# A change to a kernel

A Trainium2 kernel in raw Bass. Each change is traced through the code before it is run; then its result is given, and at the end why.

## The inputs

From the reference program:

~~~python
D_MODEL = 1024
BATCH = 1
SEQ = 256
DEPTH = 1
HEAD_DIM = 64
DIL_GROUPS = ((128, 1), (512, 4), (2048, 16))
DIL_HEADS = 4
DIL_WIDTH = len(DIL_GROUPS) * DIL_HEADS * HEAD_DIM
DIL_OUT = DIL_HEADS * HEAD_DIM
SWA_Q_HEADS = 16
SWA_KV_HEADS = 2
SWA_REP = SWA_Q_HEADS // SWA_KV_HEADS
SWA_WINDOW = 128
SWA_Q_WIDTH = SWA_Q_HEADS * HEAD_DIM
SWA_KV_WIDTH = SWA_KV_HEADS * HEAD_DIM
N_ALIBI_HEADS = SWA_Q_HEADS + len(DIL_GROUPS) * DIL_HEADS
ATTN_BLOCK = 128
SPLIT_SIZES = (DIL_WIDTH, DIL_WIDTH, DIL_WIDTH, SWA_Q_WIDTH, SWA_KV_WIDTH, SWA_KV_WIDTH, D_MODEL, D_MODEL)
SPLIT_POINTS = tuple(sum(SPLIT_SIZES[:i + 1]) for i in range(len(SPLIT_SIZES) - 1))
IN_COLS = sum(SPLIT_SIZES)
N_EXPERTS = 32
TOP_K = 4
D_FF = 1024
SWIGLU_LIMIT = 7.0
SWIGLU_ALPHA = 1.702
MOE_BLOCK = 128
LN_EPS = 1e-5
DEEPNORM_ALPHA = (2 * DEPTH) ** 0.25
DEEPNORM_BETA = (8 * DEPTH) ** -0.25
NEG_INF = -1e30
DEPTH_2 = 2
GRID_W = 64
CTX_LEN = 256
N_MIXERS = 2
CHUNK = 128
A_HEADS = 8
def setup_inputs(seed=0):
    out = dict(first_inputs(seed))
    for name, value in second_inputs(seed + 1).items():
        if name != "x":
            out[name + "_2"] = value
    return out
def setup_inputs(seed=0):
    import zlib
    import numpy as np
    out = dict(_drawn_inputs(seed))
    spreads = {}
    factors = {'sinks': 4.695,
     'b_gate': 6.561,
     'b_up': 8.0,
     'b_down': 4.538,
     'ctx_2': 4.363,
     'c_ctx_2': 5.753,
     'b_mod_2': 4.662,
     'a_norm_g_2': 27.799,
     'a_norm_b_2': 30.034,
     'a_b_s_2': 35.668,
     'b_w_gate_2': 4.322,
     'b_gate_bias_2': 8.0,
     'b_gn_g_2': 64.0}
    for name, (base, spread) in spreads.items():
        noise = np.random.default_rng([zlib.crc32(name.encode()), seed]).standard_normal(out[name].shape)
        drawn = base * np.exp(spread * noise) if base else spread * noise
        out[name] = __import__('jax').numpy.asarray(drawn.astype(out[name].dtype))
    for name, factor in factors.items():
        out[name] = (out[name] * factor).astype(out[name].dtype)
    return out
~~~

## The kernel

This version passes the check below. Parts that the changes do not touch are left out, as marked.

~~~python
from contextlib import ExitStack
import numpy as np
import concourse.bass as bass
from concourse import mybir
F32 = mybir.dt.float32
U32 = mybir.dt.uint32
I32 = mybir.dt.int32
ALU = mybir.AluOpType
ACT = mybir.ActivationFunctionType
AX = mybir.AxisListType
P = 128
D = 1024
KT = D // P
T = 256
TT = T // P
# ... lines 16 to 29 left out
ALPHA2 = 4.0 ** 0.25
SHIFT1, SCALE1, GATE1, SHIFT2, SCALE2, GATE2 = range(6)
PH, PK, NKEY = 8, 16, 128
GH, DK, DV, RANK, TAU = 4, 128, 256, 16, 16.0
# ... lines 34 to 36 left out
NSLOT = 6
# ... lines 38 to 48 left out
            def _(sp):
                for name in names:
                    sp.sem_clear(self.sems[name])
# ... lines 52 to 54 left out
    def up(self, ins, name, by=1):
# ... lines 56 to 58 left out
class Chain:
    def __init__(self, marks, eng, name):
        self.marks, self.eng, self.name = marks, eng, name
    def __call__(self, ins, name=None):
        name = name or self.name
        value = self.marks.up(ins, name)
        self.eng.wait_ge(self.marks(name), value)
# ... lines 66 to 68 left out
    def plan(self, names, banks):
        table = {}
        for i, name in enumerate(names):
            bank = banks[i % len(banks)]
            table[name] = (bank, self.used[bank])
            self.used[bank] += 1
        return table
    def wait_free(self, pe, where):
        bank, nth = where
        if nth:
            pe.wait_ge(self.marks(f"bank_free{bank}"), nth)
    def fill(self, ins, where):
        ins.then_inc(self.marks(f"bank_full{where[0]}"), 1)
    def wait_full(self, eng, where):
        eng.wait_ge(self.marks(f"bank_full{where[0]}"), where[1] + 1)
    def free(self, ins, where):
        ins.then_inc(self.marks(f"bank_free{where[0]}"), 1)
    def free_chained(self, eng, ins, where):
        ins.then_inc(self.marks(f"bank_free{where[0]}"), 1)
        eng.wait_ge(self.marks(f"bank_free{where[0]}"), where[1] + 1)
# ... lines 89 to 92 left out
        for n, (name, _, _) in enumerate(chunks):
# ... lines 94 to 104 left out
    def wait(self, pe, name, i=0):
        n = self.at[name] + i
        pe.wait_ge(self.marks(f"chunk_in{n % NSLOT}"), 16 * (n // NSLOT + 1))
        return self.mem[:, n % NSLOT, :].rearrange("p (k j) -> p k j", k=KT)
    def used(self, ins, name, i=0):
        ins.then_inc(self.marks(f"chunk_used{(self.at[name] + i) % NSLOT}"), 1)
def products(nc, out, pairs):
    for i, (lhs, rhs) in enumerate(pairs):
        last = nc.tensor.matmul(out, lhs, rhs, start=i == 0, stop=i == len(pairs) - 1)
    return last
# ... lines 115 to 118 left out
        self.ring = sb("ring", [P, NSLOT, SLOT])
        self.arena = sb("arena", [P, 16384])
        self.H = sb("H", [P, 4, D])
        self.X = sb("X", [P, 4, D])
# ... lines 123 to 130 left out
        self.count = sb("count", [1, 2], I32)
        self.norms, self.rows_sent = 0, 0
        self.ps = ctx.enter_context(nc.psum_tensor("ps", [P, 8, 512], F32))
    def const(self, name):
        a, n = CONST_AT[name]
        return self.consts[:, a:a + n]
    def part(self, start, *dims):
        size = int(np.prod(dims))
        flat = self.arena[:, start:start + size]
        names = "abcd"[:len(dims)]
        if len(dims) == 1:
            return flat
        return flat.rearrange(f"p ({' '.join(names)}) -> p {' '.join(names)}",
                              **{n: d for n, d in zip(names, dims)})
# ... lines 145 to 166 left out
    for block, (at, nk) in enumerate(((0, 128), (128, 256))):
# ... lines 168 to 170 left out
        for kind, s in enumerate(seen):
            out[:, kind, at:at + nk] = np.where(s, -d, FAR)
    return out
def attention(nc, d, m, M, banks, ring):
# ... lines 175 to 179 left out
    tmp = m.part(15360, 2, T)
    rows = m.H[:, :, :].rearrange("p a b -> p (a b)")
# ... lines 182 to 186 left out
    X = m.X
    ident = m.const("ident")
# ... lines 189 to 198 left out
    bias = m.part(15872, 512)
# ... lines 200 to 202 left out
    mods = banks.plan([("mod", i) for i in range(n_mod)], [7])
    gm = banks.plan([("m", i) for i in range(KT)], [0, 1, 2, 3])
    gx = banks.plan([("x", i) for i in range(4)], [4, 5, 6, 7])
    with nc.Block() as block:
        @block.gpsimd
        def _(pool):
            for i in range(n_mod):
                pool.wait_ge(M("mod_staged"), i + 1)
                for g in range(4):
                    col = (4 * (i % (n_mod // 2)) + g) * 512
                    pool.dma_start(d["mod"][i // (n_mod // 2), :, col:col + 512], stage[32 * g:32 * g + 2, i % 2, :])\
                        .then_inc(M(f"mod_out{i % 2}"), 16)
            for i in range(2):
                pool.wait_ge(M(f"mod_out{i}"), 64 * (n_mod // 2))
        @block.sync
        def _(sp):
            sp.dma_start(xT, d["xT"]).then_inc(M("xT_in"), 16)
            ring.load(sp, 2)
            sp.dma_start(m.consts[:, :], d["consts"]).then_inc(M("consts_in"), 16)
            sp.dma_start(dist, d["dist"]).then_inc(M("dist_in"), 16)
            sp.dma_start(sinks, d["sinks"].to_broadcast([P, 16])).then_inc(M("dist_in"), 16)
            sp.dma_start(c, d["c"]).then_inc(M("c_in"), 16)
            sp.dma_start(bias[0:4 * n_mod, :], d["b_mod"]).then_inc(M("c_in"), 16)
            sp.dma_start(X[:, 0:TT, :], d["x"].rearrange("(t p) c -> p t c", p=P)).then_inc(M("x_in"), 16)
            ring.load(sp, ring.upto("w_out", 2))
# ... lines 228 to 447 left out
        def _(dve):
# ... lines 449 to 508 left out
            for i in range(KT):
                where = gm["m", i]
                banks.wait_full(dve, where)
                ins = nc.vector.tensor_tensor(tmp, m.ps[:, where[0], :].rearrange("p (a b) -> p a b", a=2), both[:, :, i, :], ALU.mult)
# ... lines 513 to 516 left out
            for i in range(4):
                half, t = i // 2, i % 2
# ... lines 519 to 521 left out
                ins = nc.vector.scalar_tensor_tensor(out=part, in0=part, scalar=ALPHA1, in1=m.ps[:, where[0], :], op0=ALU.mult, op1=ALU.add)
# ... lines 523 to 527 left out
def norm_dve(nc, dve, step, m, M, x, n, out=None):
    out = x if out is None else out
    width = x.shape[-1]
    pieces = max(1, width // 512)
    for i in range(pieces):
        piece = x[:, i * 512:(i + 1) * 512] if pieces > 1 else x
        step(nc.vector.bn_stats(m.stats[:, 16 + 6 * i:22 + 6 * i], piece))
    step(nc.vector.bn_aggr(stat(m, "mv"), m.stats[:, 16:16 + 6 * pieces]))
    step(nc.vector.tensor_scalar(stat(m, "var"), m.stats[:, 29:30], EPS, None, ALU.add), "variance_ready")
    dve.wait_ge(M("std_ready"), n)
    step(nc.vector.reciprocal(stat(m, "rstd"), stat(m, "std")))
    step(nc.vector.tensor_scalar(out, x, m.stats[:, 28:29], stat(m, "rstd"), ALU.subtract, ALU.mult))
def norm_act(nc, act, m, M, n):
    act.wait_ge(M("variance_ready"), n)
# ... lines 542 to 551 stand in the diff
# ... lines 552 to 575 left out
        self.hT = m.part(2048, 4, 2, SLOTS)
# ... lines 577 to 580 left out
    n0 = m.norms
# ... lines 582 to 586 left out
        def _(sp):
            load_rows(sp, M, m, [d["lns"][i:i + 1, :] for i in range(4)])
            for dst, src in ((x.router, d["router_w"]), (x.router_b[0:1, :], d["router_b"]), (x.b_gate[0:NE, :], d["b_gate"]),
                             (x.b_up[0:NE, :], d["b_up"]), (x.b_down[0:NE, :], d["b_down"])):
                sp.dma_start(dst, src).then_inc(M("router_in"), 16)
            ring.load(sp, ring.at["moe"] + NSLOT)
            sp.dma_start(m.X[:, 2:4, :], d["ctx"].rearrange("(t p) c -> p t c", p=P)).then_inc(M("ctx_in"), 16)
            sp.wait_ge(M("ctx_in"), 16)
# ... lines 595 to 629 left out
        def _(act):
            for t in range(TT):
                norm_act(nc, act, m, M, n0 + t + 1)
            for i in range(4):
                t, half = i // 2, i % 2
                where = turn["t", i]
                banks.wait_full(act, where)
                ins = nc.scalar.activation(x.yT[:, 4 * half:4 * half + 4, t * P:(t + 1) * P],
                                           m.ps[:, where[0], :].rearrange("p (k c) -> p k c", k=4), ACT.Copy)
                banks.free_chained(act, ins, where)
                act.sem_inc(M("yT_ready"), 1)
            for t in range(TT):
                act.wait_ge(M("top_ready"), t + 1)
                nc.scalar.activation(x.exp[:, 0:TOPK], x.exp[:, 0:TOPK], ACT.Exp).then_inc(M("top_exp"), 1)
# ... lines 644 to 692 left out
def moe(nc, d, m, M, banks, ring):
# ... lines 694 to 698 left out
    n0 = m.norms
# ... lines 700 to 705 left out
    def at(p, e, base=0):
# ... lines 707 to 711 left out
    def picked(p, e, base=0):
        return e + base if p == 0 else (p - 1) * (NE + 1) + e + base
    def overflow(eng, body):
        count = eng.value_load(m.count[0:1, 0:1], min_val=0, max_val=T)
# ... lines 716 to 718 left out
    with nc.Block() as block:
# ... lines 720 to 796 left out
                        last = nc.tensor.transpose(m.ps[:, 6, j * P:(j + 1) * P], x.h[:, j * P:(j + 1) * P], m.const("ident"))
# ... lines 798 to 802 left out
                        last = nc.tensor.matmul(m.ps[:, 4, t * P:(t + 1) * P], x.weigh[:, t, :], m.const("ident"), start=True, stop=True)
# ... lines 804 to 841 left out
        def _(dve):
# ... lines 843 to 851 left out
                nc.vector.tensor_copy(x.select[0:NE, :], m.const("ident")[0:NE, bass.ds(e, 1)].to_broadcast([NE, SLOTS]))\
# ... lines 853 to 891 left out
            for t in range(TT):
                X = m.X[:, t, :]
# ... lines 894 to 898 left out
def mod_row(d, layer, stream, which):
    return d["mod"][layer, stream:stream + 1, which * D:(which + 1) * D]
def modulate(nc, d, m, M, banks, ring, layer, scale, shift, tiles):
    hT = m.part(0, KT, tiles * P)
    plan = banks.plan([(t, n) for t in range(tiles) for n in range(2)], list(range(8)))
    base = M.n.get("h_ready_now", 0)
    with nc.Block() as block:
        @block.sync
        def _(sp):
            load_rows(sp, M, m, [mod_row(d, layer, s, w) for s in range(tiles // 2) for w in (scale, shift)])
            if (layer, scale) == (1, SCALE1):
                ring.load(sp, ring.at["b_w_in"] + NSLOT)
        @block.vector
        def _(dve):
# ... lines 913 to 976 stand in the diff
    u = m.part(4096, tiles, D)
    v = m.part(8192, tiles, D)
    w_s = m.H[:, 0, :].rearrange("p (h c) -> p h c", h=8)
# ... lines 980 to 996 stand in the diff
            for n in range(4):
                w = ring.wait(pe, "a_w_in", n)
# ... lines 999 to 1003 left out
                pe.wait_ge(M(f"bank_full{where[0]}"), where[1] + 1)
                pe.sem_inc(M(f"chunk_used{(ring.at['a_w_in'] + n) % NSLOT}"), 1)
# ... lines 1006 to 1016 left out
            for t in range(tiles):
                pe.wait_ge(M("gated_ready"), t + 1)
                for n in range(2):
                    where = turned[t, n]
                    banks.wait_free(pe, where)
                    for k in range(4):
                        c = (4 * n + k) * P
# ... lines 1024 to 1038 stand in the diff
                where = z[n, t]
# ... lines 1040 to 1051 left out
            for t in range(tiles):
                for n in range(2):
                    where = turned[t, n]
                    banks.wait_full(act, where)
                    ins = nc.scalar.activation(hT[:, 4 * n:4 * n + 4, t * P:(t + 1) * P],
# ... lines 1057 to 1066 stand in the diff
                V = v[:, t, :]
                norm_dve(nc, dve, step, m, M, V, n0 + t + 1)
                step(nc.vector.tensor_tensor(V, V, row(m, 0), ALU.mult))
                step(nc.vector.tensor_tensor(V, V, row(m, 1), ALU.add), "v_normed")
            for t in range(tiles):
                dve.wait_ge(M("z_ready"), 3 * tiles + t + 1)
                for n in range(2):
                    where = mixed[t, n]
                    banks.wait_full(dve, where)
                    half = slice(n * 512, (n + 1) * 512)
                    bias = b_s[:, 4 * n:4 * n + 4].rearrange("p (h c) -> p h c", c=1).to_broadcast([P, 4, P])
                    ins = nc.vector.tensor_tensor(tmp[:, half].rearrange("p (h c) -> p h c", h=4),
# ... lines 1079 to 1094 stand in the diff
    groups = [(t, p, i) for t in range(tiles) for i in range(2) for p in range(2)]
    sc = banks.plan(groups, [4, 5, 6, 7])
    L = f"_{layer}"
    with nc.Block() as block:
        @block.sync
        def _(sp):
            sp.dma_start(keys, d["keys"][layer]).then_inc(M("keys_in"), 16)
            ring.load(sp, ring.at[f"w_q{layer}"] + 2 + NSLOT - FREE_SLOTS)
        @block.tensor
        def _(pe):
            for h in range(PH):
                if h % 4 == 0:
                    w = ring.wait(pe, f"w_q{layer}", h // 4)
# ... lines 1108 to 1127 left out
        def _(act):
            for h in range(PH):
                where = q["q", h]
                banks.wait_full(act, where)
                banks.free_chained(act, nc.scalar.activation(qT[:, h, :], m.ps[:, where[0], 0:tok], ACT.Copy), where)
                act.sem_inc(M("qT_ready" + L), 1)
            by_pair = out[:, 0:tiles * PAIRS * SCORES].rearrange("p (i a k) -> p i a k", a=2, k=SCORES // 2)
            for t, p, i in groups:
                where = sc[t, p, i]
                banks.wait_full(act, where)
                pair = t * PAIRS + 2 * i
                banks.free(nc.scalar.activation(by_pair[:, pair:pair + 2, p, :], m.ps[:, where[0], :].rearrange("p (i k) -> p i k", i=2),
                                                ACT.Copy), where)
        @block.vector
        def _(dve):
            at = tiles * PAIRS * SCORES
            dve.wait_ge(M("qT_ready" + L), PH)
            nc.vector.memset(out[:, at:at + SCORES], 0.0).then_inc(M("list_ended"), 1)
            dve.wait_ge(M("list_ended"), layer + 1)
class Search:
    def __init__(self, nc, dve, m, M, total):
        self.nc, self.dve, self.m, self.M, self.n, self.total = nc, dve, m, M, 0, total
        at = (4 * PAIRS + 1) * SCORES
        def part(size):
            nonlocal at
            at += size
            return pair_scores(m)[:, at - size:at]
# ... lines 1155 to 1159 left out
        self.sums = part(2 * PK * PK)
# ... lines 1161 to 1169 left out
        for ins in instructions:
# ... lines 1171 to 1173 left out
    def stage(self, n, scores_at, exp_count):
        v = self.nc.vector
        s, rest, best, best_at, top, top_at = self.s, self.rest, self.best, self.best_at, self.top, self.top_at
        sums = self.sums.rearrange("p (h k) -> p h k", h=2)
# ... lines 1178 to 1211 left out
        elif n in (14, 15):
            half, rows_ = n - 14, 2 * PK
# ... lines 1214 to 1221 left out
        elif n == 16:
            z3 = self.z.rearrange("p (a h o) -> p a h o", a=2, o=1)
            self.each([v.tensor_copy(self.z[:, 0:2], top[:, :, 0])])
            v.tensor_tensor(top, top, z3[:, 0, :, :].to_broadcast([P, 2, PK]), ALU.subtract).then_inc(self.M("peer_top"), 1)
# ... lines 1226 to 1233 left out
        elif n == 19:
            self.each([v.scalar_tensor_tensor(out=self.m.idx, in0=self.found[:, 0, :], scalar=float(NKEY), in1=self.found[:, 1, :],
                                              op0=ALU.mult, op1=ALU.add)])
# ... lines 1237 to 1243 stand in the diff
    sums = banks.plan([(t, n) for t in range(tiles) for n in range(2)], list(range(2 * tiles)))
# ... lines 1245 to 1250 stand in the diff
                with pool.Fori(0, pairs) as i:
                    for hh in range(2):
                        done = i * 2 * PK + ((first + t) * slots + hh * PK)
                        pool.wait_ge(M("idx_ready"), i * 2 + ((first + t) * PH + layer + hh + 1))
                        for lot in range(PK // LOT):
                            for table, bufs, free, arrived in ((d[f"u{layer}"], u_buf, "u_free", "u_in"),
                                                               (d[f"v{layer}"], v_buf, "v_free", "v_in")):
                                for j in range(LOT):
                                    k = lot * LOT + j
                                    b = k % BUFS
                                    pool.wait_ge(M(free), done + k + 1)
# ... lines 1262 to 1265 left out
        def _(dve):
# ... lines 1267 to 1272 left out
            for n in range(SEARCH_END + 1):
                head.stage(n, slice(0, SCORES), searched + 1)
# ... lines 1275 to 1281 stand in the diff
                    def stage(n):
                        following.stage(n, bass.ds(i * SCORES + (t * PAIRS + 1) * SCORES, SCORES), i + (done + 1))
                    for hh in range(2):
                        for k in range(PK):
                            b = k % BUFS
                            dve.wait_ge(M(f"u_in{b}"), arrivals(t, i, hh, k))
                            nc.vector.scalar_tensor_tensor(out=u_buf[b], in0=u_buf[b], scalar=1.0, in1=m.H[:, t, :], op0=ALU.mult,
                                                           op1=ALU.mult, accum_out=m.dots[:, k:k + 1]).then_inc(M("u_free"), 1)
# ... lines 1290 to 1299 left out
                            if k == LOT - 1:
                                dve.wait_ge(M("v_free"), i * 2 * PK + ((first + t) * slots + hh * PK + BUFS))
                                nc.vector.tensor_copy(cur[1 - hh], m.idx[:, (1 - hh) * PK:(2 - hh) * PK]).then_inc(M("idx_ready"), 1)
# ... lines 1303 to 1308 stand in the diff
            top = Search(nc, None, m, M, None).top
            def search_exp(count):
                act.wait_ge(M("peer_top"), count)
# ... lines 1312 to 1317 stand in the diff
                            search_exp(i + (searched + t * PAIRS + 2))
                        for k in range(PK):
                            n = (first + t) * slots + hh * PK + k
                            if k % LOT == 0:
                                act.wait_ge(M("u_free"), i * 2 * PK + (n + LOT + BUFS))
                                a = slice(k, k + LOT)
                                nc.scalar.activation(m.act[:, a], m.dots[:, a], ACT.Gelu_apprx_tanh).then_inc(M("gelu_done"), 1)
# ... lines 1325 to 1330 stand in the diff
                pe.sem_inc(M("v_free"), BUFS)
            for t in range(tiles):
                out = [m.ps[:, sums[t, n][0], :] for n in range(2)]
                for n in range(2):
                    banks.wait_free(pe, sums[t, n])
# ... lines 1336 to 1346 left out
                            last.then_inc(M("v_free"), 1)
# ... lines 1348 to 1354 stand in the diff
    k_end = m.part(0, tiles, 2, GH * DK)
    v = m.part(4096, tiles, D)
# ... lines 1357 to 1360 left out
    yT = m.part(0, KT, T)
    H = m.H[:, :, :].rearrange("p a b -> p (a b)")
    qT = H[:, 0:1024].rearrange("p (h t) -> p h t", h=GH)
    kT = H[:, 1024:2048].rearrange("p (h t) -> p h t", h=GH)
    glT = H[:, 2048:3072].rearrange("p (j t) -> p j t", j=2)
# ... lines 1366 to 1368 left out
    w_gate = X2[:, 256:1280].rearrange("p (j n) -> p j n", j=2)
    E = m.ring[:, 4:6, :].rearrange("p a b -> p (a b)")
    q_in = E[:, 0:2048].rearrange("p (j h t) -> p j h t", j=2, h=GH)
    k_in = E[:, 2048:4096].rearrange("p (j h t) -> p j h t", j=2, h=GH)
    S = E[:, 4096:5120].rearrange("p (j b e) -> p j b e", j=2, b=2)
    att = E[:, 5120:6144].rearrange("p (b c) -> p b c", b=2)
    decay = E[:, 6144:6208]
    ab = E[:, 6208:7232].rearrange("p (b c) -> p b c", b=2)
# ... lines 1377 to 1388 stand in the diff
    outs = banks.plan([("o", h) for h in range(GH)], [0, 1])
# ... lines 1390 to 1392 left out
    for h in range(GH):
        for s in range(7):
            for j in range(2):
# ... lines 1396 to 1401 stand in the diff
            sp.dma_start(w_gl, d["b_w_gl"]).then_inc(M("gla_in"), 16)
# ... lines 1403 to 1408 stand in the diff
            for j in range(2):
                where = proj["gl", j]
                banks.wait_free(pe, where)
# ... lines 1412 to 1417 stand in the diff
                if kind in ("kT", "qT"):
                    for half in range(2):
# ... lines 1420 to 1425 left out
                if n + 1 == len(jobs) or jobs[n + 1][1] != chunk:
                    pe.wait_ge(M(f"bank_full{where[0]}"), where[1] + 1)
# ... lines 1428 to 1440 stand in the diff
                    where = cums["b", j, i]
# ... lines 1442 to 1452 left out
                    banks.fill(nc.tensor.matmul(m.ps[:, where[0], :], m.const(("after", "before")[j]), g[:, t, j, :], start=True, stop=True), where)
# ... lines 1454 to 1462 left out
            def scores(h):
                where = atts["att", h]
                banks.wait_free(pe, where)
                for j in range(2):
                    for t in range(TT):
                        cols = slice(t * P, (t + 1) * P)
# ... lines 1469 to 1503 left out
            for t in range(TT):
                pe.wait_ge(M("y_gla"), t + 1)
                for n in range(2):
                    where = turned[t, n]
                    banks.wait_free(pe, where)
                    for c in range(4):
                        at = (4 * n + c) * P
# ... lines 1511 to 1525 stand in the diff
            for j in range(2):
                where = proj["gl", j]
# ... lines 1528 to 1535 stand in the diff
                func, scale = ACT.Copy, 1.0
                if kind == "k":
# ... lines 1538 to 1542 left out
                else:
                    dst = (kT if kind == "kT" else qT)[:, 2 * i:2 * i + 2, :].rearrange("p a b -> p (a b)")
# ... lines 1545 to 1556 stand in the diff
# ... lines 1557 to 1583 left out
            for t in range(TT):
                for n in range(2):
                    where = turned[t, n]
                    banks.wait_full(act, where)
                    ins = nc.scalar.activation(yT[:, 4 * n:4 * n + 4, t * P:(t + 1) * P],
# ... lines 1589 to 1611 stand in the diff
                    step(nc.vector.tensor_tensor(dst[:, j, 2 * i:2 * i + 2, :].rearrange("p a b -> p (a b)"),
                                                 src[:, 2 * i:2 * i + 2, :].rearrange("p a b -> p (a b)"), ab[:, sign, :], ALU.mult), "in_ready")
# ... lines 1614 to 1617 left out
            def masked(h):
# ... lines 1619 to 1624 left out
                for j in range(2):
                    part = a[:, j * T:(j + 1) * T].rearrange("p (t i) -> p t i", t=TT)
                    mask = m.const(("fwd", "bwd")[j]).rearrange("p (o i) -> p o i", o=1).to_broadcast([P, TT, P])
                    ins = nc.vector.tensor_tensor(part, part, mask, ALU.mult)
# ... lines 1629 to 1633 left out
            for h in range(GH):
                if h + 1 < GH:
                    masked(h + 1)
                for s in range(7):
                    for j in range(2):
# ... lines 1639 to 1648 left out
                        else:
                            col = (j * GH + h) * 8 + 2 * t + c
                            ins = nc.vector.scalar_tensor_tensor(out=new, in0=S[:, j, (s - 1) % 2, :], scalar=decay[:, col:col + 1], in1=kv_,
# ... lines 1652 to 1659 left out
                banks.free_chained(dve, nc.vector.memset(m.stats[:, 40:41], 0.0), where)
            dve.wait_ge(M("gla_in"), 48)
# ... lines 1662 to 1668 stand in the diff
        m = Memory(nc, ctx)
        d = dict(d, mod=nc.dram_tensor("mod_rows", [2, 2, 6 * D], F32, kind="Internal").ap())
        M = Marks(nc, ctx)
        banks = Banks(M)
# ... lines 1673 to 1684 left out
        ring = Ring(M, m.ring, chunks)
        attention(nc, d, m, M, banks, ring)
        route(nc,d,m,M,banks,ring)
# ... lines 1688 to 1706 stand in the diff
# ... lines 1707 to 1772 left out
~~~

## The check

Each version is built for the chip and then run in the instruction-level simulator with its race detector on. The run must end, and the outputs must be finite and agree with the reference within bounds. A version can fail by a data race, a semaphore race, a deadlock, NaN or inf, wrong values, a read of memory that it has not written, or a refusal by the build. The simulator fills memory that was never written with NaN and refuses most reads of bytes that still belong to an earlier tile.

## Change 1, to the kernel above

~~~diff
--- before.py
+++ after.py
@@ -542,10 +542,13 @@
     nc.scalar.activation(stat(m, "std"), stat(m, "var"), ACT.Sqrt).then_inc(M("std_ready"), 1)
 def row(m, i):
     return m.part(12288, 4, D)[:, i, :]
-def load_rows(sp, M, m, sources):
+def load_rows(sp, M, m, sources, places=None):
     for i, src in enumerate(sources):
-        sp.dma_start(row(m, i), src.to_broadcast([P, D])).then_inc(M("rows_in"), 16)
+        sp.dma_start(places[i] if places else row(m, i), src.to_broadcast([P, D])).then_inc(M("rows_in"), 16)
     m.rows_sent += 16 * len(sources)
+def residual_rows(d, layer, which, gate, streams):
+    n = 2 * layer + which
+    return [mod_row(d, layer, s, gate) for s in range(streams)] + [d["ln_g"][n:n + 1, :], d["ln_b"][n:n + 1, :]]
 class Experts:
     def __init__(self, m):
         self.yT = m.part(0, KT, T)
@@ -913,64 +916,45 @@
             step = Chain(M, dve, "dve_step")
             dve.wait_ge(M("rows_in"), m.rows_sent)
             for t in range(tiles):
-                step(nc.vector.tensor_tensor(m.H[:, t, :], m.X[:, t, :], row(m, 2 * (t // 2)), ALU.mult))
-                step(nc.vector.tensor_tensor(m.H[:, t, :], m.H[:, t, :], row(m, 2 * (t // 2) + 1), ALU.add), "h_ready_now")
+                modulate_tile(nc, step, m, t, row(m, 2 * (t // 2)), row(m, 2 * (t // 2) + 1))
         @block.tensor
         def _(pe):
             for t in range(tiles):
-                pe.wait_ge(M("h_ready_now"), base + t + 1)
-                for n in range(2):
-                    where = plan[t, n]
-                    banks.wait_free(pe, where)
-                    for k in range(4):
-                        last = nc.tensor.transpose(m.ps[:, where[0], k * P:(k + 1) * P],
-                                                   m.H[:, t, (4 * n + k) * P:(4 * n + k + 1) * P], m.const("ident"))
-                    banks.fill(last, where)
+                turn_h(nc, pe, m, M, banks, plan, t, base + t + 1)
         @block.scalar
         def _(act):
             for t in range(tiles):
-                for n in range(2):
-                    where = plan[t, n]
-                    banks.wait_full(act, where)
-                    ins = nc.scalar.activation(hT[:, 4 * n:4 * n + 4, t * P:(t + 1) * P],
-                                               m.ps[:, where[0], :].rearrange("p (k c) -> p k c", k=4), ACT.Copy)
-                    banks.free(ins, where)
-def residual(nc, d, m, M, banks, sums, layer, gate, which, tiles, out=None):
-    n0 = m.norms
-    m.norms += tiles
-    tmp = m.part(4096, D)
-    base = M.n.get("x_done", 0)
-    with nc.Block() as block:
-        @block.sync
-        def _(sp):
-            load_rows(sp, M, m, [mod_row(d, layer, 0, gate), mod_row(d, layer, tiles // 2 - 1, gate),
-                                 d["ln_g"][2 * layer + which:2 * layer + which + 1, :], d["ln_b"][2 * layer + which:2 * layer + which + 1, :]])
-            if out is not None:
-                view = out.rearrange("a (t p) c -> p (a t) c", p=P)
-                for t in range(tiles):
-                    sp.wait_ge(M("x_done"), base + t + 1)
-                    sp.dma_start(view[:, t, :], m.X[:, t, :]).then_inc(M("stored"), 16)
-                sp.wait_ge(M("stored"), 16 * tiles)
-        @block.scalar
-        def _(act):
-            for t in range(tiles):
-                norm_act(nc, act, m, M, n0 + t + 1)
-        @block.vector
-        def _(dve):
-            step = Chain(M, dve, "dve_step")
-            dve.wait_ge(M("rows_in"), m.rows_sent)
-            for t in range(tiles):
-                X = m.X[:, t, :]
-                for n in range(2):
-                    where = sums[t, n]
-                    banks.wait_full(dve, where)
-                    half = slice(n * 512, (n + 1) * 512)
-                    ins = nc.vector.tensor_tensor(tmp[:, half], m.ps[:, where[0], :], row(m, t // 2)[:, half], ALU.mult)
-                    banks.free_chained(dve, ins, where)
-                step(nc.vector.scalar_tensor_tensor(out=X, in0=X, scalar=ALPHA2, in1=tmp, op0=ALU.mult, op1=ALU.add))
-                norm_dve(nc, dve, step, m, M, X, n0 + t + 1)
-                step(nc.vector.tensor_tensor(X, X, row(m, 2), ALU.mult))
-                step(nc.vector.tensor_tensor(X, X, row(m, 3), ALU.add), "x_done")
+                hT_out(nc, act, m, banks, plan, hT, t)
+def residual_tile(nc, dve, step, m, M, banks, sums, t, n, gate, g, b):
+    X, tmp = m.X[:, t, :], m.H[:, t, :]
+    for half in range(2):
+        where = sums[t, half]
+        banks.wait_full(dve, where)
+        cols = slice(half * 512, (half + 1) * 512)
+        ins = nc.vector.tensor_tensor(tmp[:, cols], m.ps[:, where[0], :], gate[:, cols], ALU.mult)
+        banks.free_chained(dve, ins, where)
+    step(nc.vector.scalar_tensor_tensor(out=X, in0=X, scalar=ALPHA2, in1=tmp, op0=ALU.mult, op1=ALU.add))
+    norm_dve(nc, dve, step, m, M, X, n)
+    step(nc.vector.tensor_tensor(X, X, g, ALU.mult))
+    step(nc.vector.tensor_tensor(X, X, b, ALU.add), "x_done")
+def modulate_tile(nc, step, m, t, scale, shift):
+    step(nc.vector.tensor_tensor(m.H[:, t, :], m.X[:, t, :], scale, ALU.mult))
+    step(nc.vector.tensor_tensor(m.H[:, t, :], m.H[:, t, :], shift, ALU.add), "h_ready_now")
+def turn_h(nc, pe, m, M, banks, plan, t, count):
+    pe.wait_ge(M("h_ready_now"), count)
+    for n in range(2):
+        where = plan[t, n]
+        banks.wait_free(pe, where)
+        for k in range(4):
+            last = nc.tensor.transpose(m.ps[:, where[0], k * P:(k + 1) * P],
+                                       m.H[:, t, (4 * n + k) * P:(4 * n + k + 1) * P], m.const("ident"))
+        banks.fill(last, where)
+def hT_out(nc, act, m, banks, plan, hT, t):
+    for n in range(2):
+        where = plan[t, n]
+        banks.wait_full(act, where)
+        banks.free(nc.scalar.activation(hT[:, 4 * n:4 * n + 4, t * P:(t + 1) * P],
+                                        m.ps[:, where[0], :].rearrange("p (k c) -> p k c", k=4), ACT.Copy), where)
 def chunk_mlp(nc, d, m, M, banks, ring):
     tiles = 4
     hT = m.part(0, KT, tiles * P)
@@ -980,17 +964,26 @@
     b_s = m.H[:, 1, 0:8]
     tmp = m.H[:, 2, :]
     n0 = m.norms
-    m.norms += tiles
+    m.norms += 2 * tiles
+    ends = [m.part(8192 + i * D, D) for i in range(4)]
+    mods = [m.part(12288 + i * D, D) for i in range(4)]
+    new_hT = m.part(4096, KT, tiles * P)
+    norm_rows = m.rows_sent + 32
+    base = M.n.get("h_ready_now", 0)
     z = banks.plan([(n, t) for n in range(4) for t in range(tiles)], list(range(8)))
     mixed = banks.plan([(t, n) for t in range(tiles) for n in range(2)], list(range(8)))
     turned = banks.plan([(t, n) for t in range(tiles) for n in range(2)], list(range(8)))
     sums = banks.plan([(t, n) for t in range(tiles) for n in range(2)], list(range(8)))
+    back = banks.plan([(t, n) for t in range(tiles) for n in range(2)], list(range(8)))
     with nc.Block() as block:
         @block.sync
         def _(sp):
             sp.dma_start(w_s, d["a_w_s"]).then_inc(M("mlp_in"), 16)
             sp.dma_start(b_s, d["a_b_s"]).then_inc(M("mlp_in"), 16)
             load_rows(sp, M, m, [d["a_norm"][i:i + 1, :] for i in range(2)])
+            sp.wait_ge(M("gated_ready"), tiles)
+            load_rows(sp, M, m, residual_rows(d, 0, 0, GATE1, 2), ends)
+            load_rows(sp, M, m, [mod_row(d, 0, s, w) for s in range(2) for w in (SCALE2, SHIFT2)], mods)
             ring.load(sp, ring.at["w_q0"] + 2 + NSLOT - FREE_SLOTS)
         @block.tensor
         def _(pe):
@@ -1024,15 +1017,20 @@
                         last = nc.tensor.transpose(m.ps[:, where[0], k * P:(k + 1) * P], u[:, t, c:c + P], m.const("ident"))
                     banks.fill(last, where)
             pe.wait_ge(M("gatedT_ready"), 2 * tiles)
-            for n in range(2):
-                w = ring.wait(pe, "a_w_out", n)
-                for t in range(tiles):
+            w = [ring.wait(pe, "a_w_out", n) for n in range(2)]
+            for t in range(tiles):
+                for n in range(2):
                     where = sums[t, n]
                     banks.wait_free(pe, where)
-                    last = products(nc, m.ps[:, where[0], :], [(hT[:, k, t * P:(t + 1) * P], w[:, k, :]) for k in range(KT)])
+                    last = products(nc, m.ps[:, where[0], :], [(hT[:, k, t * P:(t + 1) * P], w[n][:, k, :]) for k in range(KT)])
                     banks.fill(last, where)
-                pe.wait_ge(M(f"bank_full{where[0]}"), where[1] + 1)
+                if t >= 2:
+                    turn_h(nc, pe, m, M, banks, back, t - 2, base + t - 1)
+            for n in range(2):
+                pe.wait_ge(M(f"bank_full{sums[tiles - 1, n][0]}"), sums[tiles - 1, n][1] + 1)
                 pe.sem_inc(M(f"chunk_used{(ring.at['a_w_out'] + n) % NSLOT}"), 1)
+            for t in range(tiles - 2, tiles):
+                turn_h(nc, pe, m, M, banks, back, t, base + t + 1)
         @block.scalar
         def _(act):
             def gelu(n, t):
@@ -1057,10 +1055,16 @@
                                                m.ps[:, where[0], :].rearrange("p (k c) -> p k c", k=4), ACT.Copy)
                     banks.free_chained(act, ins, where)
                     act.sem_inc(M("gatedT_ready"), 1)
+            for t in range(tiles):
+                norm_act(nc, act, m, M, n0 + tiles + t + 1)
+                if t >= 2:
+                    hT_out(nc, act, m, banks, back, new_hT, t - 2)
+            for t in range(tiles - 2, tiles):
+                hT_out(nc, act, m, banks, back, new_hT, t)
         @block.vector
         def _(dve):
             step = Chain(M, dve, "dve_step")
-            dve.wait_ge(M("rows_in"), m.rows_sent)
+            dve.wait_ge(M("rows_in"), norm_rows)
             dve.wait_ge(M("mlp_in"), 32)
             for t in range(tiles):
                 dve.wait_ge(M("z_ready"), tiles + t + 1)
@@ -1079,16 +1083,21 @@
                                                   m.ps[:, where[0], :].rearrange("p (h c) -> p h c", h=4), bias, ALU.add)
                     banks.free_chained(dve, ins, where)
                 step(nc.vector.tensor_tensor(u[:, t, :], u[:, t, :], tmp, ALU.mult), "gated_ready")
-    return sums
+            dve.wait_ge(M("rows_in"), m.rows_sent)
+            for t in range(tiles):
+                residual_tile(nc, dve, step, m, M, banks, sums, t, n0 + tiles + t + 1, ends[t // 2], ends[2], ends[3])
+                modulate_tile(nc, step, m, t, mods[2 * (t // 2)], mods[2 * (t // 2) + 1])
 PAIRS = PH // 2
 SCORES = 4 * NKEY
-FREE_SLOTS = 3
+FREE_SLOTS = 4
+def peer_rows(m):
+    return [m.ring[:, NSLOT - FREE_SLOTS, i * D:(i + 1) * D] for i in range(4)]
 def pair_scores(m):
-    return m.ring[:, NSLOT - FREE_SLOTS:, :].rearrange("p a b -> p (a b)")
+    return m.ring[:, NSLOT - FREE_SLOTS + 1:, :].rearrange("p a b -> p (a b)")
 def scores(nc, d, m, M, banks, ring, layer, tiles):
     tok = tiles * P
-    hT = m.part(0, KT, tok)
-    qT = m.part(4096, PH, tok)
+    hT = m.part(4096, KT, tok)
+    qT = m.part(0, PH, tok)
     keys = m.part(8192, NKEY)
     out = pair_scores(m)
     q = banks.plan([("q", h) for h in range(PH)], [0, 1, 2, 3])
@@ -1237,7 +1246,12 @@
 SEARCH_END = 19
 SEARCH_STEPS = 1 + 4 * 5 + 2 + 2 * 5 + 4 + 6 + 1 + 2 + 1 + 1
 BUFS, LOT = 8, 4
-def peer(nc, d, m, M, banks, layer, tiles, first):
+def peer(nc, d, m, M, banks, layer, tiles, first, out_dram=None):
+    n0 = m.norms
+    m.norms += tiles
+    streams = tiles // 2
+    rows = peer_rows(m)
+    x_base = M.n.get("x_done", 0)
     u_buf = [m.part(b * D, D) for b in range(BUFS)]
     v_buf = [m.part((BUFS + b) * D, D) for b in range(BUFS)]
     cur = [m.cur_idx[:, 0:PK], m.cur_idx[:, PK:2 * PK]]
@@ -1245,6 +1259,15 @@
     pairs = PH // 2
     slots = PH * PK
     with nc.Block() as block:
+        @block.sync
+        def _(sp):
+            load_rows(sp, M, m, residual_rows(d, layer, 1, GATE2, streams), rows)
+            if out_dram is not None:
+                view = out_dram.rearrange("a (t p) c -> p (a t) c", p=P)
+                for t in range(tiles):
+                    sp.wait_ge(M("x_done"), x_base + t + 1)
+                    sp.dma_start(view[:, t, :], m.X[:, t, :]).then_inc(M("stored"), 16)
+                sp.wait_ge(M("stored"), 16 * tiles)
         @block.gpsimd
         def _(pool):
             for t in range(tiles):
@@ -1275,7 +1298,13 @@
             nc.vector.tensor_copy(m.wts[:, 0:2 * PK], m.wts[:, 2 * PK:4 * PK]).then_inc(M("wts_moved"), 1)
             nc.vector.tensor_copy(cur[0], m.idx[:, 0:PK]).then_inc(M("idx_ready"), 1)
             dve.wait_ge(M("wts_moved"), searched + 1)
+            dve.wait_ge(M("rows_in"), m.rows_sent)
+            step = Chain(M, dve, "dve_step")
+            def finish(t):
+                residual_tile(nc, dve, step, m, M, banks, sums, t, n0 + t + 1, rows[t // 2], rows[streams], rows[streams + 1])
             for t in range(tiles):
+                if t:
+                    finish(t - 1)
                 with dve.Fori(0, pairs) as i:
                     done = searched + t * PAIRS + 1
                     following = Search(nc, dve, m, M, lambda n: i * SEARCH_STEPS + (done * SEARCH_STEPS + n))
@@ -1303,6 +1332,7 @@
                     dve.wait_ge(M("act_ready"), i * (2 * PK // LOT) + ((first + t + 1) * slots // LOT - (pairs - 1) * 2 * PK // LOT))
                     nc.vector.tensor_copy(m.wts[:, 0:2 * PK], m.wts[:, 2 * PK:4 * PK]).then_inc(M("wts_moved"), 1)
                     dve.wait_ge(M("wts_moved"), i + (done + 1))
+            finish(tiles - 1)
         @block.scalar
         def _(act):
             searched = first * PAIRS + layer
@@ -1312,6 +1342,8 @@
                 nc.scalar.activation(top, top, ACT.Exp).then_inc(M("peer_exp"), 1)
             search_exp(searched + 1)
             for t in range(tiles):
+                if t:
+                    norm_act(nc, act, m, M, n0 + t)
                 with act.Fori(0, pairs) as i:
                     for hh in range(2):
                         if hh == 1:
@@ -1325,6 +1357,7 @@
                                 act.wait_ge(M("act_ready"), i * (2 * PK // LOT) + (n // LOT + 1))
                             act.wait_ge(M("v_free"), i * 2 * PK + (n - 3 + BUFS))
                             nc.scalar.activation(m.diag[k % 4], m.const("ident"), ACT.Copy, scale=m.act[:, k:k + 1]).then_inc(M("diag_ready"), 1)
+            norm_act(nc, act, m, M, n0 + tiles)
         @block.tensor
         def _(pe):
             if first == 0:
@@ -1348,7 +1381,6 @@
                 for n in range(2):
                     last = nc.tensor.matmul(out[n], m.const("zero"), m.H[:, t, 0:512], start=False, stop=True, skip_group_check=True)
                     banks.fill(last, sums[t, n])
-    return sums
 def gla(nc, d, m, M, banks, ring):
     tiles = 4
     hT = m.part(0, KT, tiles * P)
@@ -1377,12 +1409,17 @@
     low = X2[:, 1280:1792]
     assert [(ring.at["b_w_in"] + n) % NSLOT for n in (4, 5)] == [4, 5]
     n0 = m.norms
-    m.norms += TT * GH
+    m.norms += TT * GH + TT
+    new_hT = m.part(4096, KT, T)
+    ends = [m.part(8192 + i * D, D) for i in range(4)] + [m.part(2048, D)]
+    base = M.n.get("h_ready_now", 0)
     jobs = [("k", 0, t) for t in range(tiles)] + [("kT", 0, i) for i in range(2)]
     jobs += [("v", 1 + n, t) for n in range(2) for t in range(tiles)] + [("qT", 3, i) for i in range(2)]
     jobs += [("r", 4 + n, t) for n in range(2) for t in range(TT)]
     proj = banks.plan([("gl", j) for j in range(2)] + jobs, [0, 1, 2, 3])
-    zs = banks.plan([("z", t, j) for t in range(tiles) for j in range(2)], [4, 5])
+    gate_jobs = [(t, j) for t in range(tiles) for j in range(2)]
+    zs = banks.plan([("z", t, j) for t, j in gate_jobs], [4, 5])
+    early_ab = m.part(15360, 2, 512)
     cums = banks.plan([("b", j, i) for j in range(2) for i in range(2)], [6, 7])
     sufs = banks.plan([("e", t, j) for t in range(tiles) for j in range(2)] + ["decay"], [6, 7])
     atts = banks.plan([("att", h) for h in range(GH)], [2, 3])
@@ -1396,6 +1433,7 @@
                 kv[h, s, j] = banks.plan(["x"], [4 + 2 * j + steps[j][s][1]])["x"]
     turned = banks.plan([(t, n) for t in range(TT) for n in range(2)], [4, 5, 6, 7])
     sums = banks.plan([(t, n) for t in range(TT) for n in range(2)], [0, 1, 2, 3])
+    back = banks.plan([(t, n) for t in range(TT) for n in range(2)], [4, 5, 6, 7])
     with nc.Block() as block:
         @block.sync
         def _(sp):
@@ -1403,6 +1441,8 @@
             sp.dma_start(w_gate[0:RANK + 1, :, :], d["b_w_gate"]).then_inc(M("gla_in"), 16)
             sp.dma_start(gn, d["b_gn_g"].to_broadcast([P, D])).then_inc(M("gla_in"), 16)
             ring.load(sp, ring.at["b_w_out"] + 2 + NSLOT)
+            sp.wait_ge(M("y_gla"), 1)
+            load_rows(sp, M, m, residual_rows(d, 1, 0, GATE1, 1) + [mod_row(d, 1, 0, w) for w in (SCALE2, SHIFT2)], ends)
         @block.tensor
         def _(pe):
             pe.wait_ge(M("gla_in"), 48)
@@ -1412,6 +1452,14 @@
                 banks.fill(products(nc, m.ps[0:RANK, where[0], :], [(w_gl[:, c, j * RANK:(j + 1) * RANK], hT[:, c, :]) for c in range(KT)]), where)
             for n, job in enumerate(jobs):
                 kind, chunk, i = job
+                if n % 2 == 0 and n // 2 < len(gate_jobs):
+                    if n == 0:
+                        pe.wait_ge(M("glT_ready"), 2)
+                    t, j = gate_jobs[n // 2]
+                    where = zs["z", t, j]
+                    banks.wait_free(pe, where)
+                    banks.fill(nc.tensor.matmul(m.ps[:, where[0], :], glT[0:RANK + 1, j, t * P:(t + 1) * P], w_gate[0:RANK + 1, j, :],
+                                                start=True, stop=True), where)
                 w = ring.wait(pe, "b_w_in", chunk)
                 where = proj[job]
                 banks.wait_free(pe, where)
@@ -1428,13 +1476,6 @@
                     pe.sem_inc(M(f"chunk_used{(ring.at['b_w_in'] + chunk) % NSLOT}"), 1)
                     if n + 1 == len(jobs):
                         pe.sem_inc(M("projected"), 1)
-            pe.wait_ge(M("glT_ready"), 2)
-            for t in range(tiles):
-                for j in range(2):
-                    where = zs["z", t, j]
-                    banks.wait_free(pe, where)
-                    banks.fill(nc.tensor.matmul(m.ps[:, where[0], :], glT[0:RANK + 1, j, t * P:(t + 1) * P], w_gate[0:RANK + 1, j, :],
-                                                start=True, stop=True), where)
             pe.wait_ge(M("g_ready_gla"), tiles * 2)
             for j in range(2):
                 for i in range(2):
@@ -1511,15 +1552,18 @@
                         last = nc.tensor.transpose(m.ps[:, where[0], c * P:(c + 1) * P], o[:, t, at:at + P], m.const("ident"))
                     banks.fill(last, where)
             pe.wait_ge(M("yT_gla"), 2 * TT)
-            for n in range(2):
-                w = ring.wait(pe, "b_w_out", n)
-                for t in range(TT):
+            w = [ring.wait(pe, "b_w_out", n) for n in range(2)]
+            for t in range(TT):
+                for n in range(2):
                     where = sums[t, n]
                     banks.wait_free(pe, where)
-                    last = products(nc, m.ps[:, where[0], :], [(yT[:, c, t * P:(t + 1) * P], w[:, c, :]) for c in range(KT)])
+                    last = products(nc, m.ps[:, where[0], :], [(yT[:, c, t * P:(t + 1) * P], w[n][:, c, :]) for c in range(KT)])
                     banks.fill(last, where)
-                pe.wait_ge(M(f"bank_full{where[0]}"), where[1] + 1)
+            for n in range(2):
+                pe.wait_ge(M(f"bank_full{sums[TT - 1, n][0]}"), sums[TT - 1, n][1] + 1)
                 pe.sem_inc(M(f"chunk_used{(ring.at['b_w_out'] + n) % NSLOT}"), 1)
+            for t in range(TT):
+                turn_h(nc, pe, m, M, banks, back, t, base + t + 1)
         @block.scalar
         def _(act):
             act.wait_ge(M("glT_ones"), 1)
@@ -1528,8 +1572,16 @@
                 banks.wait_full(act, where)
                 banks.free_chained(act, nc.scalar.activation(glT[0:RANK, j, :], m.ps[0:RANK, where[0], :], ACT.Copy), where)
                 act.sem_inc(M("glT_ready"), 1)
-            for job in jobs:
+            for n, job in enumerate(jobs):
                 kind, chunk, i = job
+                if n % 2 == 0 and n // 2 < len(gate_jobs):
+                    act.wait_ge(M("abs_ready"), n // 2 + 1)
+                    a = early_ab[:, n // 2 % 2, :]
+                    nc.scalar.activation(a, a, ACT.Exp, scale=-1.0).then_inc(M("act_step"), 1)
+                    act.wait_ge(M("act_step"), n // 2 + 1)
+                    nc.scalar.activation(a, a, ACT.Ln, bias=1.0).then_inc(M("log_ready"), 1)
+                if kind == "r":
+                    act.wait_ge(M("g_ready_gla"), len(gate_jobs))
                 where = proj[job]
                 banks.wait_full(act, where)
                 src = m.ps[:, where[0], :]
@@ -1545,12 +1597,7 @@
                     scale = 1.0 if kind == "kT" else DK ** -0.5
                 banks.free_chained(act, nc.scalar.activation(dst, src, func, scale=scale), where)
                 act.sem_inc(M("gla_proj"), 1)
-            for n in range(tiles * 2):
-                act.wait_ge(M("abs_ready"), n + 1)
-                a = ab[:, n % 2, :]
-                nc.scalar.activation(a, a, ACT.Exp, scale=-1.0).then_inc(M("act_step"), 1)
-                act.wait_ge(M("act_step"), n + 1)
-                nc.scalar.activation(a, a, ACT.Ln, bias=1.0).then_inc(M("log_ready"), 1)
+            act.wait_ge(M("projected"), 1)
             for n, (j, i) in enumerate([(j, i) for j in range(2) for i in range(2)]):
                 where = cums["b", j, i]
                 banks.wait_full(act, where)
@@ -1589,23 +1636,27 @@
                                                m.ps[:, where[0], :].rearrange("p (c q) -> p c q", c=4), ACT.Copy)
                     banks.free_chained(act, ins, where)
                     act.sem_inc(M("yT_gla"), 1)
+            for t in range(TT):
+                norm_act(nc, act, m, M, n0 + TT * GH + t + 1)
+            for t in range(TT):
+                hT_out(nc, act, m, banks, back, new_hT, t)
         @block.vector
         def _(dve):
             step = Chain(M, dve, "dve_step")
             step(nc.vector.memset(glT[0:RANK + 1, :, :], 1.0), "glT_ones")
-            dve.wait_ge(M("projected"), 1)
             for n, (t, j) in enumerate([(t, j) for t in range(tiles) for j in range(2)]):
                 where = zs["z", t, j]
                 banks.wait_full(dve, where)
                 z = m.ps[:, where[0], :]
                 step(nc.vector.tensor_copy(low, z))
-                a = ab[:, n % 2, :]
+                a = early_ab[:, n % 2, :]
                 ins = nc.vector.scalar_tensor_tensor(out=a, in0=z, scalar=-1.0, in1=low, op0=ALU.mult, op1=ALU.max)
                 banks.free_chained(dve, ins, where)
                 dve.sem_inc(M("abs_ready"), 1)
                 dve.wait_ge(M("log_ready"), n + 1)
                 step(nc.vector.scalar_tensor_tensor(out=g[:, t, j, :], in0=low, scalar=0.0, in1=a, op0=ALU.min, op1=ALU.subtract), "g_ready_gla")
             dve.wait_ge(M("gla_proj"), len(jobs))
+            dve.wait_ge(M("projected"), 1)
             for n, (j, i) in enumerate([(j, i) for j in range(2) for i in range(2)]):
                 for sign, (dst, src) in enumerate(((q_in, qT), (k_in, kT))):
                     dve.wait_ge(M("exp_ready_gla"), 2 * n + sign + 1)
@@ -1662,7 +1713,10 @@
             for t in range(TT):
                 step(nc.vector.tensor_tensor(o[:, t, :], o[:, t, :], gn, ALU.mult))
                 step(nc.vector.tensor_tensor(o[:, t, :], o[:, t, :], r[:, t, :], ALU.mult), "y_gla")
-    return sums
+            dve.wait_ge(M("rows_in"), m.rows_sent)
+            for t in range(TT):
+                residual_tile(nc, dve, step, m, M, banks, sums, t, n0 + TT * GH + t + 1, ends[0], ends[1], ends[2])
+                modulate_tile(nc, step, m, t, ends[3], ends[4])
 LASTING = ("bank_", "chunk_", "dve_step", "rows_in", "variance_ready", "std_ready", "consts_in")
 def program(nc, d, out):
     with ExitStack() as ctx:
@@ -1688,19 +1742,13 @@
         moe(nc,d,m,M,banks,ring)
         M.retire(LASTING)
         modulate(nc, d, m, M, banks, ring, 0, SCALE1, SHIFT1, 4)
-        sums = chunk_mlp(nc, d, m, M, banks, ring)
-        residual(nc, d, m, M, banks, sums, 0, GATE1, 0, 4)
-        modulate(nc, d, m, M, banks, ring, 0, SCALE2, SHIFT2, 4)
+        chunk_mlp(nc, d, m, M, banks, ring)
         scores(nc, d, m, M, banks, ring, 0, 4)
-        sums = peer(nc, d, m, M, banks, 0, 4, 0)
-        residual(nc, d, m, M, banks, sums, 0, GATE2, 1, 4)
+        peer(nc, d, m, M, banks, 0, 4, 0)
         modulate(nc, d, m, M, banks, ring, 1, SCALE1, SHIFT1, 4)
-        sums = gla(nc, d, m, M, banks, ring)
-        residual(nc, d, m, M, banks, sums, 1, GATE1, 0, 2)
-        modulate(nc, d, m, M, banks, ring, 1, SCALE2, SHIFT2, 2)
+        gla(nc, d, m, M, banks, ring)
         scores(nc, d, m, M, banks, ring, 1, 2)
-        sums = peer(nc, d, m, M, banks, 1, 2, 4)
-        residual(nc, d, m, M, banks, sums, 1, GATE2, 1, 2, out)
+        peer(nc, d, m, M, banks, 1, 2, 4, out)
 def chunked(w):
     lead = w.shape[:-2]
     n = w.shape[-1] // 512
~~~

### Trace

1. The hunks, in order.
 - `load_rows` gains `places`. `residual_rows` is new and returns `streams`+2 DRAM rows.
 - `residual` is split into `residual_tile`, `modulate_tile`, `turn_h` and `hT_out`. The product scratch moves from `m.part(4096, D)` to `m.H[:, t, :]`.
 - `chunk_mlp` gains `ends` (arena 8192..12288), `mods` (12288..16384), `new_hT` (4096..8192), the plan `back`, 2*tiles norms and a wait on `gated_ready`.
 - The output matmuls become t-major, with `turn_h` two tiles behind. ACT and DVE gain tails.
 - `FREE_SLOTS` goes from 3 to 4, with `peer_rows` in ring slot 2. `pair_scores` stays at slot 3. `scores` swaps its `hT` and `qT` places.
 - `peer` gains a sync block, `finish(t)` on DVE and `norm_act` on ACT.
 - `gla` interleaves the gate jobs, uses `early_ab` (15360..16384), and gains the same tail plus `new_hT` at 4096.
 - `program` drops the separate `residual` and second `modulate` calls.

2. Row counts in `chunk_mlp`. `norm_rows = m.rows_sent + 32` is taken before the sync body runs. That body adds 32, then 64 and 64. DVE first waits for base+32. The later eight DMAs follow `sp.wait_ge(M("gated_ready"), tiles)`, so they cannot fill the first count early. The final wait uses base+160, which is the full sum. Closed.

3. Do `ends` and `mods` overwrite live data? `ends` covers `v`, which the mixing matmuls read. `mods` covers `row(m, 0)` and `row(m, 1)`. `gated_ready` reaches 4 only after DVE has consumed every `mixed` bank and finished its use of the norm rows. PE has then finished reading `v`. The `gated_ready` wait closes this.

4. `new_hT` covers `u`. ACT writes tile 0 there after `wait_full` on `back[0, n]`. Those fills come after every `u` transpose on PE, and matmuls complete in program order by the Trainium skill's TensorE page. Writing `H[0]`, `H[1]` and `H[2]` overwrites `w_s`, `b_s` and the old `tmp`. Their last readers precede the last `gated_ready` or are themselves chained DVE steps. Closed.

5. Does the two-tile lag deadlock?
 - `sums[t, n]` and `back[t, n]` both use banks 2t and 2t+1.
 - At t=2, PE fills banks 4 and 5, then `turn_h` of tile 0 waits for base+1 and for banks 0 and 1 to be freed. DVE frees those in tile 0, and ACT serves its norm with `n0 + tiles + 1`.
 - At ACT's t=2, the norm needs sums 2, already filled before that turn.
 - At t=3, PE needs only DVE's tile 1 for the turn. The last two turns need tiles 2 and 3, whose sums are already filled.
 - The tail waits on `sums[3, 0]` and `sums[3, 1]`, banks 6 and 7, before raising `chunk_used` for both weights.
 No cycle appears.

6. Ring slots. The `b_w_in` assertion gives `at["b_w_in"] % 6 == 0`, so `w_q0` sits in slots 4 and 5 and `a_w_out` in 2 and 3. The new limit `at["w_q0"] + 2 + 6 - 4` permits `b_w_in` chunks 0 and 1, in slots 0 and 1. Slot 2 is then free for the four rows of 1024 elements in `peer_rows`. `b_w_in` chunk 2 arrives in `modulate` for layer 1, after `peer`. Whether `a_w_in` and `a_w_out` are already requested before `chunk_mlp` depends on lines of `moe` that are left out, so nothing is claimed there.

7. `scores` now reads `hT` at 4096 and writes `qT` at 0. For four tiles these are 4096..8192 and 0..4096, with `keys` at 8192. `hT_out` wrote exactly that `hT` shape and place. Disjoint and initialised.

8. `peer`, first `finish`. With layer 0, `tiles` = 4, `sums[t, n]` uses banks 2t and 2t+1. DVE runs tile 0's `Fori`, then at t=1 calls `finish(0)`. ACT calls `norm_act(n0 + 1)` before its own tile-1 loop, so DVE's `std_ready` wait is served. The last tile has `finish(3)` paired with `norm_act(n0 + tiles)`. The row counts include all four DMAs before `finish`. The control flow closes.

9. Who else still reads `m.H[:, 0, :]` when `finish(0)` uses it as scratch? The DVE dot products read it, but they are earlier and feed the activation path that PE needed for the tile. PE ends each tile with:
 `for n in range(2):`
 `last = nc.tensor.matmul(out[n], m.const("zero"), m.H[:, t, 0:512], start=False, stop=True, skip_group_check=True)`
 `banks.fill(last, sums[t, n])`
 Both matmuls read the same columns 0:512 of `m.H[:, t, :]`. The n=0 matmul raises `bank_full0` and the n=1 matmul raises `bank_full1`.

10. On DVE, `residual_tile` at half 0 does `banks.wait_full(dve, where)` with `where = sums[0, 0]`. It then writes `tmp[:, cols]` with `tmp = m.H[:, t, :]` and `cols = slice(0, 512)`. This wait covers only the n=0 matmul. The n=1 matmul follows on PE and can still be streaming `m.H[:, 0, 0:512]`. Its increment on bank 1 is awaited only at half 1, after the first write has been issued and chained.

11. Could another wait order them? DVE's waits in its loop are on semaphores raised by the loop's engines, before the closing matmuls, and between its loop and this write it waits only on `bank_full0`. `wait_full` is a wait for `where[1] + 1` on bank 0 alone. PE issue order places n=1 after n=0, which makes its read later than the event DVE observes. The Trainium skill's overview states that engines run in parallel and synchronise only through semaphores. So the read on PE and the write on DVE are unordered. The product of zero keeps the number harmless if the bytes are finite, but the access pair remains a race. The old `residual` used `m.part(4096, D)` after the block, so it did not touch these bytes.

12. The same pair recurs for tiles 1, 2 and 3 and in layer 1. A middle trip, `finish(1)`, waits for bank 2 and writes `H[1, 0:512]` while the matmul into bank 3 reads it. The last trip, `finish(3)`, has banks 6 and 7 in the same places.

13. Remaining places, briefly. In `gla`, each z matmul is filled before DVE's `abs_ready`, and ACT's n-th gate step uses PE's matmul issued ahead of the matching job. The zs banks 4 and 5 are separate from proj banks 0..3, so no cycle shows. `early_ab` is guarded by the `g_ready_gla` wait before the `r` jobs. The placement of `o` and `r` is in left-out lines. These parts run after the layer-0 `peer`.

14. Ranking. The `chunk_mlp` and `scores` changes close as far as printed. The first fault met is in layer-0 `peer`: the DVE write to `m.H[:, 0, 0:512]` against PE's second zero matmul, with no semaphore between them on any schedule. The forecast is that the race detector reports it.

Verdict before the run: it fails with a data race (chance of passing: 6 in 100).

### Result

The version failed with a data race.

~~~text
RaceCondition: Single-core race (core 0)
WRITE(sb_H) without proper synchronization with prior op READ(sb_H) which is PE instruction #4153, but this WRITE is only synchronized with PE instructions through #4152.
Prior Instruction I-8750 :  PE Matmult out=[dt.float32@ps_set+512:[[4096, 128], [1, 512]]] in=[dt.float32@sb_H_set:[[4096, 128], [1, 512]], dt.float32@sb_consts_set+1026:[[1154, 128], [1, 128]]] start_tensor_calc=False stop_tensor_calc=True tile_size=(128, 128) tile_position=(0, 0)  update:S[bank_full1]++1
Current Instruction I-6851 : DVE TensorTensor wait:S[bank_full0]>=20 out=[dt.float32@sb_H_set:[[4096, 128], [1, 512]]] in=[dt.float32@ps_set:[[4096, 128], [1, 512]], dt.float32@sb_ring_set+8192:[[24576, 128], [1, 512]]] op=AluOpType.mult  update:S[bank_free0]++1
~~~

## Trying a fix

Steps 9 to 11 found this: I-8750, PE #4153, is the n=1 zero matmul raising `bank_full1`; I-6851 waits only for `bank_full0>=20`, PE #4152. Reading half n's own columns puts each overwritten half behind its matching bank wait, at every tile and both layers.

~~~diff
--- before.py
+++ after.py
@@ -1380,5 +1380,5 @@
                             last.then_inc(M("v_free"), 1)
                 for n in range(2):
-                    last = nc.tensor.matmul(out[n], m.const("zero"), m.H[:, t, 0:512], start=False, stop=True, skip_group_check=True)
+                    last = nc.tensor.matmul(out[n], m.const("zero"), m.H[:, t, n * 512:(n + 1) * 512], start=False, stop=True, skip_group_check=True)
                     banks.fill(last, sums[t, n])
 def gla(nc, d, m, M, banks, ring):
~~~

The write of columns 0:512 now follows the only closing matmul that reads them, and the write of 512:1024 follows `bank_full1`. Both halves of `H` hold finite data, so the zero product stays zero, and no count changes. The remaining risk is a fault hidden later: the reordered `gla`, whose `o`, `r` and `g` places are left out, or an opening matmul in `peer` that is not printed. Chance of passing: 77 in 100.

The patched version passed the check.

The run reports no race between the closing pair's reads and the writes of the bytes they read. The n=1 read is still unordered with the half-0 write, but it now reads other columns. The patched version was not run on a chip. The patch cures the fault: the product stays zero, and the write of each half now follows a wait for the only closing matmul that reads that half. It adds no wait, gives up no overlap and keeps the whole change. The feared `gla` fault did not appear.

## Why change 1 failed

A wait on one matmul's semaphore covers nothing issued after it: the rule is in the code and the message. The message's ring operand at 8192, the start of slot 2, is the `peer_rows` gate, which places the write in `peer`.



On a chip the overlap is equally unordered, since the Trainium skill's overview says engines synchronise only through semaphores. With a stationary operand of zeros (by its name), finite bytes, old or new, add zero, so the result likely stays right (not run).

The trace in hindsight. The forecast was right, by the real cause. Steps 9 to 11 decided it.

Step 1 is false in "`residual` is split into `residual_tile`, `modulate_tile`, `turn_h` and `hT_out`": only `residual_tile` comes from `residual`; the other three are taken from the body of `modulate`.

Step 1 is also false in "gains 2*tiles norms": `m.norms += 2 * tiles` replaces `m.norms += tiles`, a gain of 4.

Steps 6 and 13 left their doubts to omitted lines. The patched version's pass settles, in the simulator, the open questions of the ring requests and the `gla` placements, as the patch alters neither.

To carry over. When scratch moves into a buffer that another engine still reads, list every reader up to the last, including zero-valued closing matmuls, and check that the waits before each write cover every one of them that reads the written bytes, not just the bank being evacuated.
